# A change to a kernel

A Trainium2 kernel in raw Bass. Each change is traced through the code before it is run; then its result is given, and at the end why.

## The inputs

From the reference program:

~~~python
D_MODEL = 1024
BATCH = 1
SEQ = 512
DEPTH = 2
GRID_W = 64
CTX_LEN = 256
N_MIXERS = 2
NORM_EPS = 1e-6
DN_QK_HEADS = 8
DN_V_HEADS = 16
DN_HEAD_K = 128
DN_HEAD_V = 128
DN_KEY_DIM = DN_QK_HEADS * DN_HEAD_K
DN_VAL_DIM = DN_V_HEADS * DN_HEAD_V
DN_CONV_DIM = 2 * DN_KEY_DIM + DN_VAL_DIM
DN_CONV_K = 5
DN_CHUNK = 64
DN_IN_DIM = DN_CONV_DIM + DN_VAL_DIM + 4 * DN_V_HEADS
DT_MIN = 0.001
DT_MAX = 0.1
ATT_Q_HEADS = 8
ATT_KV_HEADS = 2
ATT_HEAD_DIM = 128
ATT_Q_DIM = ATT_Q_HEADS * ATT_HEAD_DIM
ATT_KV_DIM = ATT_KV_HEADS * ATT_HEAD_DIM
ATT_IN_DIM = ATT_Q_DIM + 2 * ATT_KV_DIM + ATT_Q_DIM
ATT_BLOCK = 128
ROPE_THETA = 10000.0
N_DN_LAYERS = (DEPTH + N_MIXERS - 1) // N_MIXERS
N_ATT_LAYERS = DEPTH // N_MIXERS
F32 = jnp.float32
DEPTH_2 = 1
N_MEM = 256
MAX_POS_OFFSET = 1024
BLOCK = 128
RMS_EPS = 1e-6
NEG_INF = -1e30
MLA_HEADS = 8
MLA_NOPE = 64
MLA_ROPE = 32
MLA_V = 64
MLA_QK_DIM = MLA_NOPE + MLA_ROPE
MLA_Q_RANK = 384
MLA_KV_RANK = 256
DIL_GROUPS = 3
def setup_inputs(seed=0):
    out = dict(first_inputs(seed))
    for name, value in second_inputs(seed + 1).items():
        if name != "x":
            out[name + "_2"] = value
    return out
def setup_inputs(seed=0):
    import zlib
    import numpy as np
    out = dict(_drawn_inputs(seed))
    spreads = {}
    factors = {'norm_g': 6.398,
     'dn_o_norm_g': 8.0,
     'att_q_norm_g': 8.0,
     'att_k_norm_g': 8.0,
     'mla_q_norm_2': 3.714,
     'g_mem_2': 3.301,
     'conv_b_2': 6.98}
    for name, (base, spread) in spreads.items():
        noise = np.random.default_rng([zlib.crc32(name.encode()), seed]).standard_normal(out[name].shape)
        drawn = base * np.exp(spread * noise) if base else spread * noise
        out[name] = __import__('jax').numpy.asarray(drawn.astype(out[name].dtype))
    for name, factor in factors.items():
        out[name] = (out[name] * factor).astype(out[name].dtype)
    return out
~~~

## The kernel

This version passes the check below. Parts that the changes do not touch are left out, as marked.

~~~python
import itertools
import math
from contextlib import ExitStack
import numpy as np
import concourse.bass as bass
from concourse import mybir
F32 = mybir.dt.float32
I32 = mybir.dt.int32
ALU = mybir.AluOpType
ACT = mybir.ActivationFunctionType
AX = mybir.AxisListType.X
MUL, ADD, SUB, MAX = ALU.mult, ALU.add, ALU.subtract, ALU.max
LN_SET = "natural_log_exp_and_others"
T_ALL, T_CTX, T_LAT = 768, 256, 512
T_PAD, HALF_PAD = 770, 385
EPS = 1e-6
STAGE = {word: stage for stage, words in {
    "mod": "mod sc mu0",
    "dn": "proj raw pads tap conv silu nrm turn v kn z pair osum osq ored orstd onrm fin y",
    "inv": "inv solve solved spread clean unit0 unit",
    "norms": "mu1 pre post ffn end",
    "qk": "qk qkn",
    "mla": "cq cqn ckv ckvn uq uk vm kr ang sin cos wkr0 km mla",
    "dil": "dil dil0 dil1 dil2 hp",
    "mem": "memq memk memv memn mem",
    "mix": "mix lse",
    "out": "gate branch merged wo",
}.items() for word in words.split()}
class Signals:
    def __init__(self, new_sem):
        self.new_sem, self.sems, self.counts, self.events = new_sem, {}, {}, {}
        self.engine, self.dry = None, True
    def of(self, engine):
        self.engine = engine
    def real(self):
        self.dry, self.counts = False, {}
    def count(self, event, sem, by):
        if sem not in self.sems:
            self.sems[sem] = self.new_sem(sem)
        self.counts[sem] = self.counts.get(sem, 0) + by
        if self.dry:
            assert event not in self.events, event
            self.events[event] = sem, self.counts[sem]
        assert self.events[event] == (sem, self.counts[sem]), event
        return self.sems[sem], by
    def mark(self, name, *which):
        return self.count((name, *which), self.engine + "_" + STAGE.get(name.split("_")[0], name.split("_")[0]), 1)
    def landed(self, name, *which):
        return self.count((name, *which), name, 16)
    def at(self, name, *which):
        if self.dry:
            return None, 0
        sem, value = self.events[(name, *which)]
        return self.sems[sem], value
class Issued:
    def then_inc(self, sem, by):
        return self
class Dry:
    def __init__(self):
        self.matmul = self.transpose = self.activation = self.tensor_tensor = self.issue
        self.tensor_scalar = self.scalar_tensor_tensor = self.tensor_copy = self.reciprocal = self.issue
        self.tensor_reduce = self.reduce_max = self.memset = self.dma_start = self.issue
        self.preload_act_table_set = self.issue
    def issue(self, *operands, **more):
        return Issued()
    def wait_ge(self, sem, value):
        pass
class Line:
    def __init__(self, e):
        self.e, self.met = e, {}
    def wait_ge(self, sem, value):
        if self.met.get(id(sem), 0) < value:
            self.met[id(sem)] = value
            self.e.wait_ge(sem, value)
class Tensor(Line):
    def __init__(self, e):
        super().__init__(e)
        self.matmul, self.transpose = e.matmul, e.transpose
class Vector(Line):
    def __init__(self, e):
        super().__init__(e)
        self.tensor_tensor, self.tensor_scalar, self.tensor_copy = e.tensor_tensor, e.tensor_scalar, e.tensor_copy
        self.scalar_tensor_tensor, self.reciprocal = e.scalar_tensor_tensor, e.reciprocal
        self.tensor_reduce, self.reduce_max, self.memset = e.tensor_reduce, e.reduce_max, e.memset
class Scalar(Line):
    def __init__(self, e):
        super().__init__(e)
        self.activation, self.dma_start = e.activation, e.dma_start
        self.preload_act_table_set = e.preload_act_table_set
class Pool(Line):
    def __init__(self, e):
        super().__init__(e)
        self.tensor_tensor, self.tensor_copy, self.memset = e.tensor_tensor, e.tensor_copy, e.memset
class Sync(Line):
    def __init__(self, e):
        super().__init__(e)
        self.dma_start = e.dma_start
def bc(ap, axis, shape):
    return ap.unsqueeze(axis).to_broadcast(shape)
# ... lines 100 to 106 stand in the diff
    a = np.zeros((128, NCONST), np.float32)
    i = np.arange(128)
    r, c = i[:, None], i[None, :]
    def put(name, value):
        a[:, slice(*CONST[name])] = value
    put("ident", np.eye(128))
    put("ones", 1.0)
    put("tri", np.concatenate([r <= c, r >= c], 1))
# ... lines 115 to 127 stand in the diff
        rot[64 + m, 80 + m] = 1.0
    put("perm96", rot)
    put("eps", EPS)
    put("lnq", math.log(128.0 ** -0.5))
    invf = np.zeros((128, 1), np.float32)
    f = np.float32(10000.0) ** (-np.arange(16, dtype=np.float32) / np.float32(16))
    invf[64:80, 0] = f
    invf[80:96, 0] = f
    put("invf", invf)
    return a
def join_table():
    r, eye = np.arange(128), np.tile(np.eye(64), (2, 1))
    return np.stack([np.concatenate([eye * ((r // b) % 2 == 1 - d)[:, None] for _ in range(4) for d in range(2)], 1)
                     for b in (16, 32)]).astype(np.float32)
def axial_tables():
    t = np.arange(512)
    row, col = (t // 64).astype(np.float32), (t % 64).astype(np.float32)
    inv = np.float32(10000.0) ** (-np.arange(0, 64, 2, dtype=np.float32) / np.float32(64))
# ... lines 146 to 152 stand in the diff
    r, c = i[:, None], i[None, :]
    slopes = np.exp2(-8.0 * np.arange(1, 13, dtype=np.float32) / 12).astype(np.float32)
    out = []
    def table(slope, dist, valid, dilation):
        out.append(np.where(valid, -slope * (dist * dilation).astype(np.float32), np.float32(NEG)))
    for h in range(4):
        table(slopes[3 * h], r + 128 - c, c >= r, 1)
        table(slopes[3 * h], r - c, r >= c, 1)
    for h in range(4):
        table(slopes[3 * h + 1], r - c, r >= c, 4)
    for h in range(4):
        table(slopes[3 * h + 2], r - c, (r >= c) & (r // 32 == c // 32), 16)
    out.append(np.zeros((128, 384)))
    out.append(np.where(r >= c, np.float32(0), np.float32(NEG)))
    return np.concatenate(out, 1).astype(np.float32)
VECS = {}
NVEC = 0
for _name, _w in [("ada_b", 48), ("norm_g", 16), ("conv", 160), ("cvec", 16), ("final_g", 8), ("qn_g", 1),
                  ("kn_g", 1), ("pre_mix", 8), ("b_gate", 24), ("mla_q", 3), ("mla_kv", 2), ("g_mem", 8),
                  ("post_mix", 8), ("pre_ffn", 8), ("conv_b", 44), ("conv_w", 132), ("post_ffn", 8), ("o_norm", 1)]:
    VECS[_name] = (NVEC, NVEC + _w)
    NVEC += _w
DN_OUT = [0, 1, 2, 3, 4, 5, 6, 7, 8, 9, 12, 13, 10, 11, 14, 15]
JOINS = [("p", 16), ("y", 16)] + [(what, 32) for what in ("x", "p", "y")] + [("x", 64), ("w", 64), ("y", 64)]
SEVEN = ("P1", "P2", "P6", "P5", "P7", "P3", "P4")
def dn_order():
    def project(j):
        return [("proj", j, n, part) for n in range(4) for part in range(4)]
    def conv(j, n, first=0, last=5):
        return [("conv", j, n, q) for q in range(first, last)]
    def unit(j, p, name):
        return [("pair", j, p, name, part) for part in range(2)]
    def norms(j, n):
        return [("norm_sq", j, n), ("norm", j, n), ("norm_x", j, n), ("turn", j, n)]
    def scaled(j, *chunks):
        return [(what, j, c) for c in chunks for what in ("qk", "at")]
    def masked(j):
        return [("pt", j, c) for c in (4, 2, 5, 0, 1, 3)]
    def grams(*chunks):
        return [x for c in chunks for x in (("spread", 0, c), ("exp", 0, c))]
    p = project(0)
    yield from p[:6]
    yield from conv(0, 0)
    yield from p[6:8]
    yield "ab", 0
    yield from conv(0, 1)
    yield from p[8:10]
    yield "ab", 1
    yield "silu", 0, 0, 1
    yield "norm_sq", 0, 0
    yield p[10]
    yield "ab", 2
    yield "norm", 0, 0
    yield p[11]
    yield "norm_x", 0, 0
    yield "norm_sq", 0, 1
    yield "ab", 3
    yield "ab", 4
    yield "norm", 0, 1
    yield p[12]
    yield "norm_x", 0, 1
    yield "kn", 0
    yield from grams(0, 1)
    yield p[13]
    z = unit(0, 2, "P1") + unit(0, 2, "P2")
    yield from (("gram", 0, 0), ("gram", 0, 1), *scaled(0, 0), p[14], *scaled(0, 1))
    yield from (*grams(4, 2), p[15])
    yield from (("gram", 0, 4), ("gram", 0, 2), *grams(3), *z[:1], *scaled(0, 4))
    yield from (*scaled(0, 2), ("gram", 0, 3), *z[1:3], *conv(0, 2, 0, 2), *scaled(0, 3), *grams(5), *conv(0, 2, 2, 3))
    yield from (*z[3:], ("gram", 0, 5), *scaled(0, 5), ("pair_add", 0, 2, "P2"), *conv(0, 2, 3), *unit(1, 0, "P1"), *conv(0, 3, 0, 2))
    for j in range(8):
        k = j + 1
        zh = [x for name in SEVEN for x in unit(j, 2, name)]
        def z_add(name):
            return [("pair_add", j, 2, name)]
        yield "clean", j
        if j < 7:
            yield from unit(k, 0, "P6") if j else unit(1, 0, "P2") + unit(1, 0, "P6")
            if j:
                yield "sum_o", j - 1
# ... lines 233 to 318 left out
        within, after, scale = ([[] for _ in range(6)] for _ in range(3))
# ... lines 320 to 376 left out
    at, live, free, pending = 0, [], list(range(lanes)), []
# ... lines 378 to 394 left out
        while pending and not any(row is x for x in live for row in pending[0][1]):
# ... lines 396 to 429 left out
def program(nc, D):
    ctx = ExitStack()
    with ctx:
        S = Signals(lambda name: ctx.enter_context(nc.semaphore(name)))
        at, mark, landed = S.at, S.mark, S.landed
        WORDS = 57232
        arena = ctx.enter_context(nc.sbuf_tensor("arena", [128, WORDS], F32))
        ps = ctx.enter_context(nc.psum_tensor("ps", [128, 8, 512], F32))
# ... lines 438 to 445 left out
        def K(name, a=0, b=None):
            lo, hi = CONST[name]
            return cst[:, lo + a:hi if b is None else lo + b]
# ... lines 449 to 451 left out
        ident, ones, eps = K("ident"), K("ones"), K("eps")
# ... lines 453 to 504 left out
        ada1, acc1 = ([arena[:, at_Yf + a:at_Yf + a + n] for a in where] for n, where in (
# ... lines 506 to 516 left out
        qT4, zT = take(8 * 512), take(8 * 512)
        kT2, vN2, ax = take(2 * T_ALL), take(6 * 256), take(1024)
        mark_n = top[0]
        sqb1, rsb = take(T_ALL), take(T_ALL)
# ... lines 521 to 536 left out
        posi, pos, ang, rn, rr2 = (take(512) for _ in range(5))
# ... lines 538 to 722 left out
        def partners(size, d):
            a = (size // 32) * 64 + d * 32
            return bc(K("join", a, a + 32).rearrange("p (b t) -> p b t", t=size), 1, [128, 4, 32 // size, size])
# ... lines 726 to 738 left out
        perm96 = cst[0:96, CONST["perm96"][0]:CONST["perm96"][1]]
# ... lines 740 to 970 left out
        def tensor_program(e):
            S.of("pe")
            emptied = {b: None for b in range(8)}
            def take_banks(*banks):
                for b in banks:
                    if emptied[b]:
                        e.wait_ge(*at(*emptied[b]))
            def leave_banks(event, *banks):
                for b in banks:
                    emptied[b] = event
# ... lines 981 to 1063 left out
            def ab(step):
# ... lines 1065 to 1076 left out
                elif step == 2:
                    e.wait_ge(*at("ab_g"))
                    take_banks(4, 5)
                    for d in range(2):
                        e.matmul(ps[:, 5, d * 96:d * 96 + 96].rearrange("p (c h) -> p c h", c=6),
                                 K("tri", d * 128, d * 128 + 128), gv[:, d], start=True, stop=True)
                        e.matmul(ps[:, 5, 192 + d * 96:192 + d * 96 + 96].rearrange("p (c h) -> p c h", c=6),
                                 K("strict", d * 128, d * 128 + 128), gv[:, d], start=True, stop=True)
# ... lines 1085 to 1277 left out
                    e.wait_ge(*at("scan_vn", j, s, d))
                    e.wait_ge(*at("inv_dve", j, c, "PT"))
                    for h in range(2):
                        a = place(c, d, h)
                        m = e.matmul(ps[:, 2, d * 256 + h * 128:d * 256 + h * 128 + 128], PT[:, a:a + 128],
                                     un(vn, 2 * d + h), start=True, stop=True)
                m.then_inc(*mark("scan_o_pe", j, s))
                leave_banks(("scan_o", j, s), 2)
            def finish(j):
                e.wait_ge(*at("onrm", j))
                take_banks(4, 5, 6)
                for h in range(2):
                    for c in range(6):
                        n = h * 6 + c
                        m = e.transpose(ps[:, 4 + n // 4, (n % 4) * 128:(n % 4) * 128 + 128],
                                        oF[:, c * 256 + h * 128:c * 256 + h * 128 + 128], ident)
                m.then_inc(*mark("fin_pe", j))
                leave_banks(("y", j), 4, 5, 6)
            def dn_out(n, k, parts):
                lhsT = slab("dn_out", n // 2)[:, (2 * k + n % 2) * 128:(2 * k + n % 2) * 128 + 128]
                e.wait_ge(*here("dn_out", n // 2))
                if k < 12:
                    first = max(0, k // 2 - 2) and k // 2
                    e.wait_ge(*at(f"in_y{first}", int(first == 4)))
                else:
                    e.wait_ge(*at("y", k // 2))
                for part in parts:
                    b = OUT[n % 3][part]
                    if k == 0:
                        take_banks(b)
                    o, x = (ps[:, b, 0:256], Y_CTX[k]) if part else (ps[:, b, :], Y_LAT[k])
                    m = e.matmul(o, lhsT, x, start=k == 0, stop=k == 15)
                if k == 15:
                    m.then_inc(*mark("dn_out_pe", n))
                    leave_banks(("dn_out_ev", n), *OUT[n % 3])
            for what, *which in dn_order():
                if what == "proj":
                    proj(*which)
                elif what == "out":
                    dn_out(*which)
                elif what == "ab":
                    ab(*which)
                elif what == "mod_k":
                    mod_k(*which)
                elif what == "mod_turn":
                    mod_turn(*which)
                elif what == "norm":
                    norm(*which)
                elif what == "turn":
                    turn(*which)
                elif what == "kn":
                    kn(*which)
                elif what == "pair":
                    pair_product(*which)
                elif what == "gram":
                    gram(*which)
                elif what == "x":
                    halves_x(*which[1:]) if which[0] == 64 else join_x(*which[1:])
                elif what == "p":
                    join_p(*which)
                elif what == "w":
                    halves_w(*which[1:])
                elif what == "y":
                    halves_y(*which[1:]) if which[0] == 64 else join_y(*which)
                elif what == "scan_s":
                    scan_s(*which)
                elif what == "scan_v":
                    scan_v(*which)
                elif what == "scan_u":
                    scan_u(*which)
                elif what == "scan_o":
                    scan_o(*which)
                elif what == "finish":
                    finish(*which)
            for n in range(2, 8):
                for k in range(16):
                    dn_out(n, k, (0, 1))
                for slab_ in ((), (), (0, 1), (2,), (3,), (4,), (5,), ())[n]:
                    mod_sums(1, slab_, 7 if slab_ < 4 else 6, acc1[slab_ % 2])
            leave_banks(("mod_m", 1, 0), 7)
# ... lines 1358 to 1370 stand in the diff
                    m = e.matmul(ps[:, 4, :], ones, sqn[t % 2][:, 0:512], start=True, stop=True)
                    if t >= 8:
                        m = e.matmul(ps[:, 5, 0:256], ones, sqn[t % 2][:, 512:768], start=True, stop=True)
                    m.then_inc(*mark("qkn_ms", t))
                    leave_banks(("qkn_ln", t), 4, 5)
            def modulated(k):
                e.wait_ge(*at("mu1_u", k))
                return lat(k)
            for n in range(8):
                e.wait_ge(*here("att_q", n // 4))
                take_banks(n % 4)
                product("att_q", n, slab("att_q", n // 4), 4, n % 4, 8, modulated, n % 4)
                heads_norm(n - 1)
            wv = slab("att_kv", 0).rearrange("p (k m) -> p k m", k=8)
            e.wait_ge(*here("att_kv", 0))
            for n in range(2):
                take_banks(2 * n, 2 * n + 1)
                for k in range(8):
                    w = wv[:, k, n * 128:n * 128 + 128]
                    e.matmul(ps[:, 2 * n, :], w, lat(k), start=k == 0, stop=k == 7)
                    m = e.matmul(ps[:, 2 * n + 1, 0:256], w, uT1[:, k * T_ALL:k * T_ALL + 256], start=k == 0, stop=k == 7)
                m.then_inc(*mark("att_k_pe", n))
                leave_banks(("att_k_ev", n), 2 * n, 2 * n + 1)
                heads_norm(7 + n)
            for c in range(6):
                take_banks(c % 4)
                for k in range(8):
                    m = e.matmul(ps[:, c % 4, 0:256], uT1[:, k * T_ALL + c * 128:k * T_ALL + c * 128 + 128],
                                 wv[:, k, 256:512], start=k == 0, stop=k == 7)
                m.then_inc(*mark("att_v_pe", c))
                leave_banks(("att_v_ev", c), c % 4)
                heads_norm(9 + c)
            def rows(tag, what, lane, h, q, P, width, b, scores):
                wide_ = (b, b + 1) if width > 512 else (b,)
                if what == "scores":
                    take_banks(*wide_)
                    scores(b).then_inc(*mark(f"{tag}_s", h, q))
                    leave_banks((f"{tag}_exp", h, q), *wide_)
                if what == "turn_p":
                    take_banks(*wide_)
                    e.wait_ge(*at(f"{tag}_p", h, q))
                    for c in range(width // 128):
                        m = e.transpose(psf[:, b * 512 + c * 128:b * 512 + c * 128 + 128], P[:, c * 128:c * 128 + 128], ident)
                    m.then_inc(*mark(f"{tag}_t", h, q))
                    leave_banks((f"{tag}_pt", h, q), *wide_)
            e.wait_ge(*at("qk_x", 9))
            e.wait_ge(*at("att_v_ev", 5))
            for what, *which in gqa_order():
                if what == "att_z":
                    n, part = which
                    w = slab("att_z", n // 4)
                    if part == 0:
                        e.wait_ge(*here("att_z", n // 4))
                        take_banks(7)
                    for k in range(2 * part, 2 * part + 2):
                        m = e.matmul(ps[:, 7, :], w[:, (k * 4 + n % 4) * 128:(k * 4 + n % 4) * 128 + 128], lat(k),
                                     start=k == 0, stop=k == 7)
                    if part == 3:
                        m.then_inc(*mark("att_z_pe", n))
                        leave_banks(("att_z_ev", n), 7)
                elif what == "pv":
                    h, = which
                    b, P = 6, PT_att[h % 2].rearrange("p (c q) -> p c q", c=6)
                    for q in range(4):
                        e.wait_ge(*at("att_pt", h, q))
                    take_banks(b)
                    for c in range(6):
                        m = e.matmul(ps[:, b, :], vN2[:, c * 256 + (h // 4) * 128:c * 256 + (h // 4) * 128 + 128],
                                     P[:, c, :], start=c == 0, stop=c == 5)
                    m.then_inc(*mark("att_pv", h))
                    leave_banks(("att_y", h), b)
                elif what in ("scores", "weights", "turn_p"):
                    lane, h, q = which
                    def scores(b):
                        x = qT4[:, h * 512 + q * 128:h * 512 + q * 128 + 128]
                        a = (h // 4) * T_ALL
                        e.matmul(ps[:, b, :], x, kT2[:, a:a + 512], start=True, stop=True)
                        return e.matmul(ps[:, b + 1, 0:256], x, kT2[:, a + 512:a + 768], start=True, stop=True)
                    rows("att", what, lane, h, q, P_att[lane], T_ALL, 2 * lane, scores)
            e.wait_ge(*at("att_y", 7))
# ... lines 1451 to 1485 left out
            e.matmul(ps[0:96, 5, :], perm96, kr[0:96], start=True, stop=True).then_inc(*mark("kr_rot"))
# ... lines 1487 to 1489 left out
            for h in range(8):
# ... lines 1491 to 1499 left out
                e.matmul(ps[0:96, 5 + h % 2, :], perm96, qm[0:96, h * 512:(h + 1) * 512], start=True, stop=True).then_inc(
# ... lines 1501 to 1762 left out
        def scalar_program(e):
# ... lines 1764 to 1768 left out
            def mean_square(tag, n, width, b, squares, src, rstd, div, ready, free=None):
# ... lines 1770 to 1777 left out
                e.activation(rstd[:, 0:width], psf[:, b * 512:b * 512 + width], ACT.Ln, bias=eps, scale=1.0 / div).then_inc(
# ... lines 1779 to 1785 left out
            def root(tag, width, b, rstd):
                e.wait_ge(*at(f"{tag}_ms"))
                e.activation(rstd, psf[:, b * 512:b * 512 + width], ACT.Ln, bias=eps, scale=1.0 / 1024.0).then_inc(
# ... lines 1789 to 1801 left out
            e.activation(rstd0, psf[:, 1536:1536 + T_PAD], ACT.Ln, bias=eps, scale=1.0 / 1024.0).then_inc(*mark("mu0_r", 0))
# ... lines 1803 to 1814 left out
            def ab(step):
# ... lines 1816 to 1822 left out
                elif step == 1:
# ... lines 1824 to 1828 left out
                    e.activation(tm2, tm2, ACT.Ln, bias=K("ones", 0, 1), scale=1.0).then_inc(*mark("ab_sp", 2))
# ... lines 1830 to 1882 left out
            def norm(j, n):
# ... lines 1884 to 1889 left out
                e.activation(rsA, psf[:, b * 512:b * 512 + T_ALL], ACT.Ln, bias=eps).then_inc(*mark("nrm_ln", j, n))
                e.wait_ge(*at("nrm_ln", j, n))
                if n == 0:
                    m = e.activation(rsA, rsA, ACT.Exp, scale=-0.5, bias=K("lnq"))
# ... lines 1894 to 1978 left out
            def sum_sq(j):
                e.wait_ge(*at("ored", j))
                e.activation(o_ms, o_ms, ACT.Ln, bias=eps, scale=1.0 / 128).then_inc(*mark("orstd", j, 0))
# ... lines 1982 to 2049 left out
            e.dma_start(ax, D["axial"]).then_inc(*landed("in_ax"))
            def heads_norm(t):
# ... lines 2052 to 2055 left out
                if t:
                    e.wait_ge(*at("qkn_x", t - 1))
                e.activation(rsb[:, 0:width], psf[:, 2048:2048 + width], ACT.Ln, bias=eps, scale=1.0 / 128.0).then_inc(
# ... lines 2059 to 2065 left out
            for n in range(8):
                x = qT4[:, n * 512:(n + 1) * 512]
# ... lines 2068 to 2072 left out
            for n in range(2):
                x = kT2[:, n * T_ALL:(n + 1) * T_ALL]
# ... lines 2075 to 2123 left out
            e.activation(r1sq, ps[:, 4, :], ACT.Ln, bias=eps, scale=1.0 / 1024.0).then_inc(*mark("fin_r", 0))
# ... lines 2125 to 2129 left out
            e.activation(r2, r2, ACT.Ln, bias=eps, scale=1.0 / 1024.0).then_inc(*mark("pre_r", 0))
# ... lines 2131 to 2134 left out
            e.activation(sinT[P96], rr2[P96], ACT.Sin).then_inc(*mark("sin"))
            e.wait_ge(*at("ang_c"))
            e.activation(cosT[P96], ang[P96], ACT.Sin).then_inc(*mark("cos"))
            e.preload_act_table_set(LN_SET)
            e.wait_ge(*at("cos"))
# ... lines 2140 to 2307 left out
        def vector_program(e):
# ... lines 2309 to 2427 left out
            def qk(j, c):
                e.wait_ge(*at("inv_act", j, c, "KB"))
                e.tensor_tensor(qk_of(c), bc(ps[:, gram_bank(j, c), 128:256], 1, [128, 2, 128]),
                                K("tri").rearrange("p (d s) -> p d s", d=2), MUL).then_inc(*mark("inv_dve", j, c, "QK"))
# ... lines 2432 to 2524 left out
                if j < 6:
                    o = oF.rearrange("p (h n) -> p h n", h=2)
                    o1, o2 = o[:, :, 256:768], o[:, :, 0:256]
                else:
                    o1, o2 = g[:, :, 258:770], g[:, :, 0:256]
                e.wait_ge(*at("z_silu", j))
                e.wait_ge(*at("fin_pe", j))
                e.scalar_tensor_tensor(o1, t[:, :, 256:768], V("o_norm"), g[:, :, 258:770], MUL, MUL)
                e.scalar_tensor_tensor(o2, t[:, :, 0:256], V("o_norm"), g[:, :, 0:256], MUL, MUL).then_inc(*mark("y", j))
            for what, *which in dn_order():
                if what == "conv":
                    conv(*which)
                elif what == "ab":
                    ab(*which)
                elif what == "mod_turn" and which == [5]:
                    e.wait_ge(*at("mod_tr", 5))
                    mod_add(0, True, 7)
                elif what == "norm_sq":
                    norm_sq(*which)
                elif what == "norm_x":
                    norm_x(*which)
                elif what == "turn":
                    turn(*which)
                elif what == "qk":
                    qk(*which)
                elif what == "at":
                    at_(*which)
                elif what == "pt":
                    pt(*which)
                elif what == "solve":
                    solve(*which)
                elif what == "x" and which[0] == 32:
                    join_x(*which[1:])
                elif what == "x" and which[0] == 64:
                    halves_x(*which[1:])
                elif what == "p":
                    join_p(*which)
                elif what == "scan_s":
                    scan_s(*which)
                elif what == "scan_v":
                    if which[1] < 5:
                        scan_v(*which)
                elif what == "scan_u":
                    scan_u(*which)
                elif what == "scan_o":
                    scan_o(*which)
                elif what == "sum_o":
                    sum_o(*which)
                elif what == "sum_sq":
                    sum_sq(*which)
                elif what == "gate_o":
                    gate_o(*which)
                elif what == "fin_y":
                    fin_y(*which)
                elif what == "pair_add":
                    pair_add(*which)
            def slab_sums(n):
                e.wait_ge(*at(f"in_ada{n % 3}", 2 + n // 3))
                if n >= 2:
                    e.wait_ge(*at("mod_sum", 1, n - 2))
                for k in range(8):
                    mod_acc(1, n, k, ada1[n % 3], acc1[n % 2])
            e.wait_ge(*at("fin_pe", 7))
            slab_sums(0)
            e.wait_ge(*at("in_h", 1))
            for n in range(8):
                o, (b, b2) = hT[:, n * T_ALL:(n + 1) * T_ALL], OUT[n % 3]
                if n >= 2:
                    add_square("mu1", n - 1, total1, squares1)
                e.wait_ge(*at("dn_out_pe", n))
                e.wait_ge(*at("mod_m", 0, 1))
                e.scalar_tensor_tensor(o[:, 256:768], ps[:, b, :], modv(0, 16 + n, 0), o[:, 256:768], MUL, ADD)
                e.scalar_tensor_tensor(o[:, 0:256], ps[:, b2, 0:256], modv(0, 16 + n, 1), o[:, 0:256], MUL, ADD).then_inc(
                    *mark("dn_out_ev", n))
                if 1 <= n <= 5:
                    slab_sums(n)
                if n == 5:
                    e.wait_ge(*at("mod_sum", 1, 3))
                    mod_add(1, False, 7)
            e.wait_ge(*at("mod_sum", 1, 5))
# ... lines 2605 to 2615 stand in the diff
                e.tensor_tensor(x, x, sqb1[:, 0:512], ADD).then_inc(*mark("qk_x", t))
            for t in range(11):
                if t:
                    r = t - 1
                    rotate(r, qT4[:, r * 512:(r + 1) * 512] if r < 8 else kT2[:, (r - 8) * T_ALL + 256:(r - 7) * T_ALL])
                if t < 10:
                    x, g = (qT4[:, t * 512:(t + 1) * 512], V("qn_g")) if t < 8 else (
                        kT2[:, (t - 8) * T_ALL:(t - 7) * T_ALL], V("kn_g"))
                    e.wait_ge(*at("qkn_r", t))
                    e.scalar_tensor_tensor(x, x, g, rsb[:, 0:512 if t < 8 else T_ALL], MUL, MUL).then_inc(*mark("qkn_x", t))
            def rows(tag, what, lane, h, q, P, small, width, b, es, bias=None, den=None, nm=None):
                sm, P, x = small[:, lane * 8:lane * 8 + 8], P[:, 0:width], psf[:, b * 512:b * 512 + width]
                nm, den = sm[:, 1:2] if nm is None else nm, sm[:, 2:3] if den is None else den
                if what == "scores":
                    e.wait_ge(*at(f"{tag}_s", h, q))
                    if bias is not None:
                        e.scalar_tensor_tensor(P, x, es, bias, MUL, ADD).then_inc(*mark(f"{tag}_b", h, q))
                        e.wait_ge(*at(f"{tag}_b", h, q))
                        x, es = P, 1.0
                    e.reduce_max(sm[:, 0:1], x, AX).then_inc(*mark(f"{tag}_mx", h, q))
                    e.wait_ge(*at(f"{tag}_mx", h, q))
                    e.tensor_scalar(nm, sm[:, 0:1], -es, None, MUL).then_inc(*mark(f"{tag}_nm", h, q))
                if what == "weights":
                    e.wait_ge(*at(f"{tag}_exp", h, q))
                    e.reciprocal(sm[:, 3:4], den).then_inc(*mark(f"{tag}_rd", h, q))
                    e.wait_ge(*at(f"{tag}_rd", h, q))
                    e.tensor_scalar(P, P, sm[:, 3:4], None, MUL).then_inc(*mark(f"{tag}_p", h, q))
            for what, *which in gqa_order():
                if what == "pv":
                    h, = which
                    e.wait_ge(*at("att_pv", h))
                    if h < 7:
                        e.tensor_copy(qT4[:, h * 512:(h + 1) * 512], ps[:, 6, :]).then_inc(*mark("att_y", h))
                    else:
                        x = zT[:, h * 512:(h + 1) * 512]
                        e.wait_ge(*at("att_silu", 1))
                        e.tensor_tensor(x, ps[:, 6, :], x, MUL).then_inc(*mark("att_y", h))
                elif what == "att_gate":
                    h, = which
                    x = zT[:, h * 512:(h + 1) * 512]
                    e.wait_ge(*at("att_silu", h // 4))
                    e.wait_ge(*at("att_y", h))
                    e.tensor_tensor(x, qT4[:, h * 512:(h + 1) * 512], x, MUL).then_inc(*mark("att_gate", h))
                elif what in ("scores", "weights", "turn_p"):
                    lane, h, q = which
                    rows("att", what, lane, h, q, P_att[lane], small_att, T_ALL, 2 * lane, 128.0 ** -0.5)
            for n in range(8):
                o = hT[:, n * T_ALL + 256:(n + 1) * T_ALL]
                e.wait_ge(*at("att_out_pe", n))
                e.scalar_tensor_tensor(o, ps[:, n % 4, :], modv(1, 16 + n, 0), o, MUL, ADD).then_inc(*mark("att_out_ev", n))
                if n == 0:
                    e.tensor_tensor(gp, V("final_g"), V("pre_mix"), MUL).then_inc(*mark("gp"))
                if n >= 2:
                    for v, total in enumerate((sumA, sumB)):
                        e.wait_ge(*at("fin_sq", n - 1, v))
                        if n > 2:
                            e.wait_ge(*at("fin_add", n - 2, v))
                        e.tensor_tensor(total, total, squares2[(n - 1) % 2][v], ADD).then_inc(*mark("fin_add", n - 1, v))
            def normed(tag, n, out, x, g):
                e.wait_ge(*at(f"{tag}_r", 1))
                for k in range(n):
                    e.scalar_tensor_tensor(out[:, k * 512:(k + 1) * 512], x(k), g[:, k:k + 1], r5, MUL, MUL).then_inc(
                        *mark(f"{tag}_x", k))
            e.wait_ge(*at("fin_ms", 1))
            e.wait_ge(*at("fin_r", 2))
            e.tensor_tensor(r2, ps[:, 5, :], r1sq, MUL).then_inc(*mark("fin_t"))
            e.wait_ge(*at("pre_r", 1))
            e.tensor_tensor(r12, r2, r5, MUL).then_inc(*mark("fin_r12"))
            e.wait_ge(*at("fin_r12"))
            e.wait_ge(*at("gp"))
            for to, x_tag, gain, root in ((hn, "pre_x", gp, r12), (X, "fin_x", V("final_g"), r5)):
                if to is X:
                    e.wait_ge(*at("pre_x", 7))
                for k in range(8):
                    e.scalar_tensor_tensor(to[:, k * 512:(k + 1) * 512], hT[:, k * T_ALL + 256:(k + 1) * T_ALL],
                                           gain[:, k:k + 1], root, MUL, MUL).then_inc(*mark(x_tag, k))
            TWO_PI = 2.0 * math.pi
            MAGIC = 12582912.0
            C1 = 6.28125
            C2 = float((np.array(TWO_PI - C1, np.float32).view(np.int32) & np.int32(-4096)).view(np.float32))
            C3 = TWO_PI - C1 - C2
            PI = 3.1415925
            e.wait_ge(*at("in_pos"))
            e.tensor_copy(pos[P96], posi[P96].bitcast(I32)).then_inc(*mark("ang", 0))
            e.wait_ge(*at("ang", 0))
            e.tensor_scalar(ang[P96], pos[P96], cst[0:96, CONST["invf"][0]:CONST["invf"][1]], None, MUL).then_inc(
                *mark("ang", 1))
            e.wait_ge(*at("ang", 1))
            e.tensor_scalar(rn[P96], ang[P96], 1.0 / TWO_PI, None, MUL).then_inc(*mark("ang", 2))
            e.wait_ge(*at("ang", 2))
            e.tensor_scalar(rn[P96], rn[P96], MAGIC, None, ADD).then_inc(*mark("ang", 3))
            e.wait_ge(*at("ang", 3))
            e.tensor_scalar(rn[P96], rn[P96], -MAGIC, None, ADD).then_inc(*mark("ang", 4))
            for i, c in enumerate((C1, C2, C3)):
                e.wait_ge(*at("ang", 4 + i))
                e.scalar_tensor_tensor(ang[P96], rn[P96], -c, ang[P96], MUL, ADD).then_inc(*mark("ang", 5 + i))
            e.wait_ge(*at("ang", 7))
            e.tensor_scalar(rr2[P96], ang[P96], PI, -PI, ALU.min, MAX).then_inc(*mark("ang_s"))
            e.wait_ge(*at("ang_s"))
            e.tensor_scalar(ang[P96], ang[P96], math.pi / 2, None, ADD).then_inc(*mark("ang", 8))
            e.wait_ge(*at("ang", 8))
            e.tensor_scalar(rn[P96], ang[P96], math.pi, -TWO_PI, ALU.is_gt, MUL).then_inc(*mark("ang", 9))
            e.wait_ge(*at("ang", 9))
            e.tensor_tensor(ang[P96], ang[P96], rn[P96], ADD).then_inc(*mark("ang", 10))
            e.wait_ge(*at("ang", 10))
            e.tensor_scalar(ang[P96], ang[P96], PI, -PI, ALU.min, MAX).then_inc(*mark("ang_c"))
# ... lines 2722 to 2729 left out
            e.wait_ge(*at("cos"))
# ... lines 2731 to 2981 left out
        def pool_program(e):
# ... lines 2983 to 3033 left out
            e.wait_ge(*at("cos"))
# ... lines 3035 to 3122 left out
def layout(a):
# ... lines 3124 to 3131 left out
    groups = [np.concatenate([x[:, j * n:(j + 1) * n] for x, n in ((q, 128), (k, 128), (v, 256))], 1)
              for j in range(8)]
    D["w_dn"] = np.concatenate([_tiles(g, 512) for g in groups])
# ... lines 3135 to 3140 left out
    vecs = {
        "ada_b": np.concatenate([_cols(a["ada_b"][i]) for i in range(2)], 1),
        "norm_g": np.concatenate([_cols(a["norm_g"][i]) for i in range(2)], 1),
# ... lines 3144 to 3152 left out
    D["vecs"] = np.concatenate([vecs[n] for n in VECS], 1)
    assert D["vecs"].shape == (128, NVEC)
    D["ada_w"] = np.concatenate([_tiles(a["ada_w"][i], 512) for i in range(2)])
    D["xT"] = _feat(np.concatenate([a["ctx"][0], np.zeros((2, a["x"].shape[2]), np.float32), a["x"][0]], 0))
# ... lines 3157 to 3175 left out
    D["w_br"] = np.stack([np.concatenate(_tiles(a[n][0], 512), 1) for n in ("w_br_mla_2", "w_br_dil_2", "w_br_mem_2")])
    D["w_o"] = _tiles(a["w_o_2"][0], 512)
    up = a["w_ffn_up_2"][0]
    D["w_up"] = _tiles(np.concatenate([up[:, s + 256 * n:s + 256 * n + 256] for n in range(11)
# ... lines 3180 to 3199 left out
~~~

## The check

Each version is built for the chip and then run in the instruction-level simulator with its race detector on. The run must end, and the outputs must be finite and agree with the reference within bounds. A version can fail by a data race, a semaphore race, a deadlock, NaN or inf, wrong values, a read of memory that it has not written, or a refusal by the build. The simulator fills memory that was never written with NaN and refuses most reads of bytes that still belong to an earlier tile.

## Change 1, to the kernel above

~~~diff
--- before.py
+++ after.py
@@ -100,7 +100,7 @@
 CONST = {}
 NCONST = 0
 for _name, _w in [("ident", 128), ("ones", 128), ("tri", 256), ("strict", 256), ("join", 128),
-                  ("perm", 128), ("perm96", 96), ("eps", 1), ("lnq", 1), ("invf", 1)]:
+                  ("perm96", 96), ("eps", 1), ("lnq", 1), ("invf", 1)]:
     CONST[_name] = (NCONST, NCONST + _w)
     NCONST += _w
 def constants():
@@ -115,13 +115,6 @@
     put("strict", np.concatenate([r > c, r < c], 1))
     x = np.arange(32)[None, :]
     put("join", np.concatenate([r % 64 // b == 2 * (x // b) + 1 - d for b in (16, 32) for d in range(2)], 1))
-    rot = np.zeros((128, 128), np.float32)
-    for m in range(128):
-        if m % 64 < 32:
-            rot[m + 32, m] = -1.0
-        else:
-            rot[m - 32, m] = 1.0
-    put("perm", rot)
     rot = np.zeros((128, 96), np.float32)
     for m in range(16):
         rot[80 + m, 64 + m] = -1.0
@@ -146,7 +139,8 @@
     ang = np.zeros((128, 512), np.float32)
     for m in range(128):
         ang[m] = (row if m < 64 else col) * inv[m % 32]
-    return np.concatenate([np.cos(ang), np.sin(ang)], 1).astype(np.float32)
+    sign = np.where(np.arange(128) % 64 < 32, np.float32(1), np.float32(-1))[:, None]
+    return np.concatenate([np.cos(ang), sign * np.sin(ang)], 1).astype(np.float32)
 NEG = -1e30
 def bias_tables():
     i = np.arange(128)
@@ -1358,13 +1352,6 @@
             leave_banks(("mod_m", 1, 1), 6)
             sum_squares("mu1", total1, squares1[1], 4)
             def heads_norm(t):
-                if 0 <= t - 1 < 10:
-                    r = t - 1
-                    x = qT4[:, r * 512:(r + 1) * 512] if r < 8 else kT2[:, (r - 8) * T_ALL + 256:(r - 7) * T_ALL]
-                    e.wait_ge(*at("qkn_x", r))
-                    take_banks(6)
-                    e.matmul(ps[:, 6, :], K("perm"), x, start=True, stop=True).then_inc(*mark("qk_rot", r))
-                    leave_banks(("qk_sin", r), 6)
                 if 0 <= t < 10:
                     e.wait_ge(*at("qkn_sq", t))
                     take_banks(4, 5)
@@ -2605,11 +2592,13 @@
             mod_add(1, True, 6)
             normalise("mu1", hT, uT1, rstd1)
             def rotate(t, x):
-                e.wait_ge(*at("qk_rot", t))
+                e.wait_ge(*at("qkn_x", t))
                 e.wait_ge(*at("in_ax"))
                 if t:
                     e.wait_ge(*at("qk_x", t - 1))
-                e.tensor_tensor(sqb1[:, 0:512], ps[:, 6, :], ax[:, 512:1024], MUL).then_inc(*mark("qk_sin", t))
+                for a in (0, 32, 64, 96):
+                    m = e.tensor_tensor(sqb1[a ^ 32:(a ^ 32) + 32, 0:512], x[a:a + 32], ax[a:a + 32, 512:1024], MUL)
+                m.then_inc(*mark("qk_sin", t))
                 e.tensor_tensor(x, x, ax[:, 0:512], MUL).then_inc(*mark("qk_cos", t))
                 e.wait_ge(*at("qk_sin", t))
                 e.wait_ge(*at("qk_cos", t))
~~~

### Trace

1. The hunks, in order.
 - `CONST`: the entry `("perm", 128)` goes. NCONST falls by 128, and `perm96`, `eps`, `lnq`, `invf` move down 128 words.
 - `constants()`: the 128×128 rotation matrix and `put("perm", rot)` go.
 - `axial_tables()`: the sine half (columns 512 to 1023 of `ax`) is multiplied by +1 where partition % 64 < 32, else by -1.
 - Tensor program, `heads_norm`: the matmul into bank 6, its wait on `qkn_x`, its mark `qk_rot` and `leave_banks(("qk_sin", r), 6)` go.
 - Vector program, `rotate`: the wait on `qk_rot` becomes one on `qkn_x`. One multiply from PSUM becomes four 32-partition multiplies of `x` by the sine, written to `sqb1` at partitions `a ^ 32`; only the last marks `qk_sin`.

2. Constants. `K(name)` and `cst[0:96, CONST["perm96"][0]:...]` take offsets from `CONST`, and `put` fills by the same names, so all names move together. The next line after the deleted matrix makes `rot` anew with `rot = np.zeros((128, 96), np.float32)`, so `perm96` does not depend on what was removed. The only printed use of `K("perm")` is the deleted matmul. `cst`'s allocation is left out; the printed names give no fixed size. Space shrinks.

3. Does the arithmetic agree? The old matmul gives `out[m] = sum_k perm[k, m] * x[k]`. For m=5 that is -x[37], times sin[5]. New: a=32 writes partitions 0..31 (32 ^ 32 = 0), so sqb1[5] = x[37] * ax[37], with ax[37] = -sin(ang[37]). `ang[m] = (row if m < 64 else col) * inv[m % 32]`: 37 % 32 = 5 and both partitions take `row`, so ang[37] = ang[5]. The result is -x[37]·sin[5], equal.
 For m=40, old is +x[8]·sin[40]. New: a=0 writes 32..63, sqb1[40] = x[8]·(+sin[8]), and 8 % 32 = 40 % 32. Equal.
 For m=70, old is -x[102]·sin[70]. New: a=96 writes at 64 (96 ^ 32 = 64), sign of 102 is -1 (102 % 64 = 38), and both are `col` with index 6. For m=100, a=64 writes 96..127 and the sign of 68 is +. All four agree.
 The destinations 32, 0, 96, 64 cover all 128 partitions once. The cosine half is unchanged, and the printed code reads the sine half only in `rotate`.

4. Are the four operands legal? For a=0 and a=96, `x[a:a+32]` and `ax[a:a+32, 512:1024]` are both SBUF fp32 of shape [32, 512], starting on the same quadrant. The output is [32, 512] in another quadrant. The Trainium skill's VectorE page restricts two SBUF inputs that start in different quadrants; these start together, so none is the dangerous kind A. Its model of held instructions treats an output quadrant separately from input quadrants, and says only that a change makes an instruction wait. The later full-width cosine also has both inputs at quadrant 0. PSUM is no longer an operand. Shapes match for both forms of `x`: `qT4[:, r*512:(r+1)*512]` and `kT2[:, (r-8)*T_ALL+256:(r-7)*T_ALL]` are 512 wide.

5. Can the new wait be met? The vector loop at t=0 skips rotation, waits `qkn_r` 0 and marks `qkn_x` 0. At t=1 `rotate(0)` waits `qkn_x` 0, already issued ahead on the same queue, so no cycle arises. At t=5 `rotate(4)` follows `qkn_x` 4. At t=10 `rotate(9)` follows `qkn_x` 9, and there is no eleventh norm. The wait also settles the read of `x` after its own engine wrote it, which the DRAIN that follows each op would not.

6. Is `sqb1` safe to write? At t=4, `qkn_x` 4 was marked after `qk_x` 3 on the same semaphore (`qk` and `qkn` share a stage), so its count exceeds the one of `qk_x` 3, and the printed wait for that event is met. At t=0 the old wait went through the tensor engine, which itself waited for `qkn_x` 0 and bank 6. The new wait keeps the former; any `sqb1` reader before that is in left-out lines. The chain to `qkn_x` 0 through `qkn_r` still follows `qkn_ms` 0, assuming the scalar engine's left-out lines consume it as named.

7. Does one mark serve four writes? The three unmarked writes precede the marked one on the vector queue, which the Trainium skill calls strict FIFO. The add waits `qk_sin` t and `qk_cos` t before reading `sqb1`. The printed `o1`, `o2` pair in the gate uses the same form, with `y` on the second write only, and its reader is another engine.

8. Does the cosine write run over the sine reads? Now `e.tensor_tensor(x, x, ax[:, 0:512], MUL)` overwrites the `x` that four preceding instructions read, and no wait stands between. Formerly the tensor engine's read of `x` was closed by `qk_rot`. The hazard is a write after reads on one engine. The Trainium skill's VectorE page says that the next op does not start until the pipeline empties, and that its flush is not a fence for data visibility; the measured failures there are reads after writes. A write that comes later in strict order cannot overtake an earlier instruction's reads of its input, because a flush begins after the last input is consumed. The page warns that an instruction not held may start earlier.
 Here the first read has its inputs in quadrant 0; the last, a=96, reads at 96 and writes at 64. The cosine reads at 0 and writes at 0, so by the held rule it differs from the last read quadrant (3) and last write quadrant (2). It is held, and starts only when every earlier vector instruction has finished. That closes the hazard on the chip. The detector's own treatment of this pair is not printed. The waits on `qk_x` t-1 and `ang_s` show that this kernel sometimes waits for such a pair, so a little doubt remains.

9. Removed waits and bank 6. `leave_banks(("mod_m", 1, 1), 6)` now stays the last owner until the `pv` step's `take_banks(b)` with b=6, which waits that event. The vector engine no longer reads bank 6 in rotation, so no reader is lost. Banks 4 and 5 keep `qkn_ln`. No printed line still calls `at("qk_rot", ...)`.

10. Later readers. The score matmuls read `qT4` and `kT2` after `e.wait_ge(*at("qk_x", 9))`, which is the last vector mark of the rotation and covers all ten. The 256 context columns of `kT2` are written by `qkn_x` 8 and 9, before it. The write of `ax` is still met by `e.wait_ge(*at("in_ax"))` before the first sine.

11. Nothing certain to fail was found. The riskiest new access is the in-place cosine over `x` right after four reads of it, closed by strict vector order and by the changed start quadrants that hold it. The forecast is a pass; the remaining risk is a data race reported on that pair.

Verdict before the run: it passes the check (chance of passing: 77 in 100).

### Result

The version failed with a data race.

~~~text
RaceCondition: Single-core race (core 0)
WRITE(arena) without proper synchronization with prior op READ(arena) which is DVE instruction #1529, but this WRITE is only synchronized with DVE instructions through #1528.
Prior Instruction I-13011 : DVE TensorTensor wait:S[in_ax]>=16 out=[dt.float32@arena_set+1869923:[[57232, 32], [1, 512]]] in=[dt.float32@arena_set+26211:[[57232, 32], [1, 512]], dt.float32@arena_set+37987:[[57232, 32], [1, 512]]] op=AluOpType.mult 
Current Instruction I-13015 : DVE TensorTensor out=[dt.float32@arena_set+26211:[[57232, 128], [1, 512]]] in=[dt.float32@arena_set+26211:[[57232, 128], [1, 512]], dt.float32@arena_set+37475:[[57232, 128], [1, 512]]] op=AluOpType.mult  update:S[dve_qk]++1
~~~

## Trying a fix

Step 8 found this pair. The prior op, #1529, is the a=0 sine multiply reading `x` at 26211; I-13015 is the `qk_cos` write, synchronised only through #1528. A repair can make that write wait for `qk_sin`, whose mark follows all four reads.

~~~diff
--- before.py
+++ after.py
@@ -2600,6 +2600,6 @@
                     m = e.tensor_tensor(sqb1[a ^ 32:(a ^ 32) + 32, 0:512], x[a:a + 32], ax[a:a + 32, 512:1024], MUL)
                 m.then_inc(*mark("qk_sin", t))
+                e.wait_ge(*at("qk_sin", t))
                 e.tensor_tensor(x, x, ax[:, 0:512], MUL).then_inc(*mark("qk_cos", t))
-                e.wait_ge(*at("qk_sin", t))
                 e.wait_ge(*at("qk_cos", t))
                 e.tensor_tensor(x, x, sqb1[:, 0:512], ADD).then_inc(*mark("qk_x", t))
~~~

The moved wait puts the fourth sine multiply, and the three before it in vector order, ahead of the in-place cosine. The add still waits for `qk_cos`. No mark moves, so every count stays, and `qk_sin` needs only earlier instructions, so no deadlock arises. The remaining risk is that the one mark is not taken to cover the three unmarked multiplies, or that a left-out line leaned on the removed `qk_rot` chain. A pass is likely. Chance of passing: 90 in 100.

The patched version passed the check.

The run confirms that the wait before the in-place cosine clears the report, and that one `qk_sin` mark covers the four multiplies for the detector; the patched version was not run on a chip. The patch adds the semaphore order that the detector asked for and keeps the whole change. If the skill's model of held instructions is right, a chip already started the cosine only after the four multiplies, and the wait adds no order there that was missing.

## Why change 1 failed

The rule behind the message: this detector wants a wait or an explicit drain between a VectorE read and a later VectorE write of the same bytes, and queue order does not count.

In the passing kernel the sine product read `ps[:, 6, :]`. `x` was read by the TensorE matmul, and `e.wait_ge(*at("qk_rot", t))` ordered that read before the cosine.

On a chip, by the Trainium skill's VectorE model, the cosine is held: it starts in quadrant 0, while the last input started in 3 and the last output in 2. A held instruction starts only when all earlier ones have finished. Message and skill therefore disagree; by that model only the checker objects (not run).

The trace in hindsight. Step 8 went wrong in its weighing. It found the exact pair and asked the right question, then let a chip argument settle a check that uses a race detector, and left only "a little doubt". Its held reasoning is sound. Its other argument, that a later write cannot overtake earlier reads because a flush follows the last input, is its own inference and gives the detector nothing to count.

The printed code showed the discipline. `rr2` is computed from `ang`, and a wait on `ang_s` stands before `ang` is overwritten: the same read-then-write on one engine. Step 8 cited it and discounted it.

Step 7 rests completion on strict FIFO, which is queue order only. Further support on a chip is that each of the four multiplies starts its input, its output or both in another quadrant than the instruction before it and is held; the patched version keeps that single mark and passes. Step 11 repeats the error of step 8. Steps 3 and 5, on which the values and the absence of a deadlock rest, hold.

To carry over. When a change makes a VectorE instruction read bytes that a later VectorE instruction overwrites, check that an explicit drain, or a semaphore wait that covers the reader, through its own mark or that of a later compute instruction on its queue, stands between them; this race detector does not accept queue order or the held rule for it.
